# A change to a kernel

A Trainium2 kernel in raw Bass. Each change is traced through the code before it is run; then its result is given, and at the end why.

## The inputs

From the reference program:

~~~python
D_MODEL = 1024
BATCH = 1
SEQ = 256
DEPTH = 2
CHUNK = 64
Q_BLOCK = 128
NORM_EPS = 1e-6
NEG_INF = -1e30
N_EVEN = (DEPTH + 1) // 2
N_ODD = DEPTH // 2
RWKV_HEAD_DIM = 64
RWKV_WIDTH = D_MODEL // 2
RWKV_HEADS = RWKV_WIDTH // RWKV_HEAD_DIM
DECAY_LORA = 64
ICLR_LORA = 64
GATE_LORA = 160
RWKV_GN_EPS = 1e-5 * RWKV_HEAD_DIM
RWKV_SPLITS = (RWKV_WIDTH, 2 * RWKV_WIDTH, 3 * RWKV_WIDTH,
               3 * RWKV_WIDTH + DECAY_LORA, 3 * RWKV_WIDTH + DECAY_LORA + ICLR_LORA)
RWKV_COLS = 3 * RWKV_WIDTH + DECAY_LORA + ICLR_LORA + GATE_LORA
S5_WIDTH = D_MODEL - RWKV_WIDTH
S5_GROUP = 16
S5_GROUPS = S5_WIDTH // S5_GROUP
S5_STATE = 64
S5_DT_MIN = 1e-3
S5_DT_MAX = 1e-1
IN_COLS = RWKV_COLS + S5_WIDTH
MIX_WIDTH = RWKV_WIDTH + S5_WIDTH
DIFF_HEAD_DIM = 64
DIFF_V_DIM = 2 * DIFF_HEAD_DIM
DIFF_HEADS = D_MODEL // DIFF_V_DIM
DIFF_WIDTH = DIFF_HEADS * DIFF_V_DIM
MEM_LEN = 256
MEM_HEADS = 4
MEM_HEAD_DIM = D_MODEL // MEM_HEADS
D_FF = 2816
N_EXPERTS = 8
TOP_K = 2
def setup_inputs(seed=0):
    out = dict(first_inputs(seed))
    for name, value in second_inputs(seed + 1).items():
        if name != "x":
            out[name + "_2"] = value
    return out
def setup_inputs(seed=0):
    import zlib
    import numpy as np
    out = dict(_drawn_inputs(seed))
    spreads = {}
    factors = {'norm_xattn': 4.277,
     'norm_mem': 3.4,
     'xa_q_gain': 3.645,
     'xa_k_gain': 3.684,
     'rw_k_k': 7.463,
     's5_lam_re': 200.0,
     's5_b_glu': 2.719,
     'da_lam_q1': 25.817,
     'q_norm_2': 3.664,
     'conv_b_2': 5.832,
     'da_q_gain': 4.366,
     'da_k_gain': 4.727,
     'da_lam_k2': 4.632,
     'da_sub_gain': 4.121,
     'moe_b_router': 16.68}
    for name, (base, spread) in spreads.items():
        noise = np.random.default_rng([zlib.crc32(name.encode()), seed]).standard_normal(out[name].shape)
        drawn = base * np.exp(spread * noise) if base else spread * noise
        out[name] = jnp.asarray(drawn.astype(out[name].dtype))
    for name, factor in factors.items():
        out[name] = (out[name] * factor).astype(out[name].dtype)
    return out
~~~

## The kernel

This version passes the check below. Parts that the changes do not touch are left out, as marked.

~~~python
from contextlib import ExitStack
import numpy as np
import concourse.bass as bass
from concourse import mybir
F32 = mybir.dt.float32
F32R = mybir.dt.float32r
ALU = mybir.AluOpType
ACT = mybir.ActivationFunctionType
AX_X = mybir.AxisListType.X
P = 128
T = 256
TT = T // P
D = 1024
DT = D // P
EPS = 1e-6
LAMBDA_INIT = 0.8 - 0.6 * float(np.exp(-0.3))
RING = 7
# ... lines 18 to 20 left out
N_EXPERTS = 8
D_FE = 3584
ET = D_FE // P
RW = 512
NCH = T // 64
# ... lines 26 to 30 left out
def const_arrays():
# ... lines 32 to 44 left out
    c["slots"] = np.tile(np.arange(T, dtype=f), (P, 1))
# ... lines 46 to 55 left out
    half = 16
# ... lines 57 to 73 left out
class Signal:
    def __init__(self, sem):
        self.sem, self.base, self.total = sem, 0, 0
    def tick(self, n=1):
        self.total += n
        return n
    def at(self, n):
        return self.base + n
class Chunk:
    def __init__(self, slot, use, src, dst, pos):
        self.slot, self.use, self.src, self.dst, self.pos = slot, use, src, dst, pos
        self.release = None
def build(nc, ins, out, stop):
    with ExitStack() as ctx:
# ... lines 88 to 97 left out
        col = sb("col", 5 * P)
        ident = sb("ident", P)
# ... lines 100 to 105 left out
        bank = [ctx.enter_context(nc.psum_tensor(f"bank{i}", [P, 512], F32)) for i in range(8)]
        EPS_COL, ZERO_COL, GN_COL, RS_COL, NLAM, ONE_COL, HALFPI = range(7)
        used = [0]
        def take(*shape):
            n = int(np.prod(shape))
            v = scratch[:, used[0]:used[0] + n]
            used[0] += n
            assert used[0] <= SCRATCH, used[0]
            names = " ".join(f"a{k}" for k in range(len(shape)))
            if len(shape) == 1:
# ... lines 116 to 121 stand in the diff
        def release(mark=0):
            used[0] = mark
        fence = sig("fence")
# ... lines 125 to 127 left out
        block = ctx.enter_context(nc.Block())
# ... lines 129 to 133 left out
                def _(eng):
                    eng.drain().then_inc(fence.sem, 1)
                    eng.wait_ge(fence.sem, n)
# ... lines 137 to 203 left out
        act_own, dve_own = sig("act_own"), sig("dve_own")
# ... lines 205 to 209 left out
        at = [0]
        def vec(name, src, n, w=P, rep=1):
# ... lines 212 to 241 left out
        at[0] = 2 * P
# ... lines 243 to 247 left out
        for a, n, off, w, src in loads:
# ... lines 249 to 256 left out
        def setup():
            tables = take(5, P)
            xrow, mrow = take(TT, D), take(TT, D)
            sq = take(TT, D)
            stat = take(8)
            consts_in, rows_in, vectors_in = sig("consts_in"), sig("rows_in"), sig("vectors_in")
            turned, moved, cleared = sig("turned"), sig("moved"), sig("cleared")
            @block.gpsimd
            def _(pool):
                pool.memset(tables, 0.0).then_inc(cleared.sem, cleared.tick())
                pool.memset(ones[:], 1.0).then_inc(cleared.sem, cleared.tick())
                for c, v in ((EPS_COL, EPS), (ZERO_COL, 0.0), (GN_COL, 1e-5 * 64), (RS_COL, 9 * LN2), (ONE_COL, 1.0)):
                    pool.memset(misc[:, c:c + 1], v).then_inc(cleared.sem, cleared.tick())
            @block.scalar
            def _(act):
                act.dma_start(ident[:], ins["c_ident"]).then_inc(consts_in.sem, consts_in.tick(16))
                act.dma_start(half_ones[:], ins["c_half_ones"]).then_inc(consts_in.sem, consts_in.tick(16))
                act.dma_start(xrow, ins["x"][0].rearrange("(t p) d -> p t d", p=P)).then_inc(rows_in.sem, rows_in.tick(16))
                act.dma_start(mrow, ins["mem"][0].rearrange("(t p) d -> p t d", p=P)).then_inc(rows_in.sem, rows_in.tick(16))
# ... lines 276 to 279 left out
                act.wait_ge(rows_in.sem, rows_in.at(32))
                act.wait_ge(cleared.sem, cleared.at(7))
                for t in range(TT):
                    act.activation(sq[:, t], mrow[:, t], ACT.Square, accum_out=stat[:, t:t + 1])\
# ... lines 284 to 287 left out
                ordered(act, act_own, act.activation(stat[:, 4:6], stat[:, 2:4], ACT.Exp, scale=-0.5))
                for t in range(TT):
                    act.activation(mrow[:, t], mrow[:, t], ACT.Copy, scale=stat[:, 4 + t:5 + t])\
                       .then_inc(moved.sem, moved.tick())
# ... lines 292 to 321 stand in the diff
            rows = take(TT, D)
            turned, moved, stored = sig("turned"), sig("moved"), sig("stored")
            @block.tensor
            def _(pe):
                for n in range(DT * TT):
                    t, m = divmod(n, DT)
                    if n >= 4:
                        pe.wait_ge(moved.sem, moved.at(n - 3))
                    pe.transpose(bank[n % 4][:, 0:P], h[:, m, t * P:(t + 1) * P], ident[:])\
                      .then_inc(turned.sem, turned.tick())
            @block.vector
            def _(dve):
                for n in range(DT * TT):
                    t, m = divmod(n, DT)
                    dve.wait_ge(turned.sem, turned.at(n + 1))
                    dve.tensor_copy(rows[:, t, m * P:(m + 1) * P], bank[n % 4][:, 0:P])\
                       .then_inc(moved.sem, moved.tick())
            @block.scalar
            def _(act):
                for t in range(TT):
                    act.wait_ge(moved.sem, moved.at(DT * (t + 1)))
                    act.dma_start(out[0, t * P:(t + 1) * P, :], rows[:, t]).then_inc(stored.sem, stored.tick(16))
                act.wait_ge(stored.sem, stored.at(32))
        def norm(x, groups, div, gain, dst, summer=None, eps=EPS_COL, floor=None, work=None, fence=True):
# ... lines 346 to 408 left out
        def norm_model(x, name, layer, dst, fence=True):
# ... lines 410 to 415 left out
            def _(pe):
                marks.extend(stream(pe, tiles, x, nk, copied, banks))
            @(block.scalar if by == "act" else block.vector)
            def _(eng):
                for n, (_, _, m) in enumerate(tiles):
                    eng.wait_ge(tiles_done.sem, marks[n])
                    evac(eng, n, banks[n % len(banks)][0:m, 0:T]).then_inc(copied.sem, copied.tick())
            end_phase()
        def project_rows(x, nk, parts, dst, banks=None):
# ... lines 425 to 456 left out
        def attend(items):
# ... lines 458 to 465 left out
            turned, moved, mixed, stored = sig("turned"), sig("moved"), sig("mixed"), sig("out_copied")
# ... lines 467 to 501 left out
            def _(dve):
                for i in range(N + 1):
                    if i < N:
                        it = items[i]
                        nk = it["nk"]
                        for c in range(C):
                            dve.wait_ge(scored.sem, scored.at(C * i + c + 1))
                            src = bank[(i % 2) * 2 + c][:, 0:nk]
                            sm = small[:, i % 2, 4 * c:4 * c + 4]
                            if biased:
# ... lines 512 to 516 left out
                                src = s[:, i % 2, c, 0:nk]
# ... lines 518 to 539 left out
            def _(act):
                act.preload_act_table_set(LN_EXP)
                for i in range(N + 2):
                    if i < N:
                        nk = items[i]["nk"]
                        for c in range(C):
# ... lines 546 to 548 left out
                            src = s[:, i % 2, c, 0:nk] if biased else bank[(i % 2) * 2 + c][:, 0:nk]
# ... lines 550 to 575 left out
            def _(dve):
                for t in range(DT):
                    dve.tensor_scalar(xm[:, t], memn[:, t], colv("norm_mem", 1, l * DT + t), None, ALU.mult)\
                       .then_inc(scaled.sem, scaled.tick())
            norm_model(h, "norm_xattn", l, x, fence=False)
            @block.tensor
            def _(pe):
                pe.wait_ge(scaled.sem, scaled.at(DT))
# ... lines 584 to 644 left out
            def _(pe):
                for t in range(DT):
                    pe.wait_ge(squared.sem, squared.at(t + 1))
                    mm = pe.matmul(bank[6][:, 0:T], ones[:], sq[:, t], start=t == 0, stop=t == DT - 1)
                mm.then_inc(summed.sem, summed.tick())
# ... lines 650 to 692 left out
            def _(pool):
                for i in range(FT):
                    pool.wait_ge(acts_hi.sem, acts_hi.at(i + 1))
                    pool.tensor_tensor(acts[:, 1, i], prod[:, i % 2], acts[:, 0, i].bitcast(F32), ALU.subtract)\
                        .then_inc(acts_lo.sem, acts_lo.tick())
        def swiglu():
# ... lines 699 to 709 left out
            def free(pe, n):
                i = 2 * (n // 4 - 1) + n % 2
                s_ = gated if n % 4 < 2 else multiplied
# ... lines 713 to 748 left out
        def add_down(value, dst=None):
            dst = h if dst is None else dst
            @block.vector
            def _(dve):
                dve.wait_ge(tiles_done.sem, value)
                for b in range(4):
                    two = dst[:, 2 * b:2 * b + 2]
                    src = bank[4 + b][:, :].rearrange("p (a b) -> p a b", a=2)
# ... lines 757 to 764 left out
            def _(dve):
                for t in range(DT):
                    dve.wait_ge(normed.sem, normed.at(t + 1))
                    dve.tensor_tensor(h[:, t], h[:, t], y[:, t], ALU.add)
            end_phase()
        def load_const(dst, name, where=None):
            s_ = sig("consts_in")
            @block.scalar
            def _(act):
                act.dma_start(dst, ins[name]).then_inc(s_.sem, s_.tick(16))
# ... lines 775 to 785 left out
            def _(pool):
                pool.memset(kz, 0.0)
            @block.vector
            def _(dve):
                for i, (a, b) in enumerate((("da_lam_q1", "da_lam_k1"), ("da_lam_q2", "da_lam_k2"))):
                    dve.tensor_tensor(lam[:, i:i + 1], colv(a), colv(b), ALU.mult)\
                       .then_inc(lam_ready.sem, lam_ready.tick())
                dve.tensor_scalar(misc[:, 8:9], colv("da_sub_gain"), 1.0 - LAMBDA_INIT, None, ALU.mult)
            @block.tensor
            def _(pe):
                pe.wait_ge(lam_ready.sem, lam_ready.at(2))
                pe.matmul(bank[5][:, 0:2], ones[:], lam[:, 0:2], start=True, stop=True)\
                  .then_inc(summed_lam.sem, summed_lam.tick())
            @block.scalar
            def _(act):
                act.wait_ge(summed_lam.sem, summed_lam.at(1))
                act.activation(lam[:, 2:4], bank[5][:, 0:2], ACT.Exp).then_inc(lam_ready.sem, lam_ready.tick())
                act.wait_ge(consts_in.sem, consts_in.at(16))
            @block.vector
            def _(dve):
                dve.wait_ge(lam_ready.sem, lam_ready.at(3))
                ordered(dve, dve_own, dve.tensor_tensor(lam[:, 4:5], lam[:, 3:4], lam[:, 2:3], ALU.subtract))
                dve.tensor_scalar(misc[:, NLAM:NLAM + 1], lam[:, 4:5], -LAMBDA_INIT, None, ALU.add)
# ... lines 809 to 820 left out
            def _(dve):
                for c in range(2):
                    r = slice(64 * c, 64 * c + 64)
                    dve.tensor_copy(kz[r, :, c, :], k[r])
# ... lines 825 to 873 left out
            def _(act):
                act.wait_ge(ready.sem, ready.at(1))
                act.dma_start(board, vec_[0:6, :]).then_inc(boarded.sem, boarded.tick(16))
                act.wait_ge(boarded.sem, boarded.at(16))
                diagonals = bass.AP(board.tensor, 0, [[1, P], [384, 6], [1, T]])
                act.dma_start(hank, diagonals).then_inc(boarded.sem, boarded.tick(16))
            end_phase()
            release(mark)
        def hybrid(l):
# ... lines 883 to 900 left out
            def _(pool):
                pool.memset(akz, 0.0)
                pool.memset(fkz, 0.0)
            @block.vector
            def _(dve):
                dve.tensor_copy(sel[0:6], ident[0:6, 0:6, None].to_broadcast([6, 6, T]))
            @block.scalar
            def _(act):
                act.wait_ge(consts_in.sem, consts_in.total)
# ... lines 910 to 943 left out
            def _(pe):
                for k in range(DT):
                    mm = pe.matmul(bank[0][0:6, 0:T], cf[1].dst[:, k, P:P + 6], x[:, k], start=k == 0, stop=k == DT - 1)
                mm.then_inc(tiles_done.sem, tiles_done.tick())
                cf[1].release = (tiles_done.sem, tiles_done.total)
# ... lines 949 to 951 left out
            def _(dve):
                dve.wait_ge(tiles_done.sem, got)
                ordered(dve, dve_own, dve.tensor_scalar(z[r6], bank[0][r6, 0:T], colv("b_f", 1, l)[r6], None, ALU.add))
                dve.scalar_tensor_tensor(out=az[r6], in0=z[r6], scalar=-1.0, in1=z[r6], op0=ALU.mult, op1=ALU.max)\
                   .then_inc(ready.sem, ready.tick())
            @block.scalar
            def _(act):
                act.wait_ge(ready.sem, ready.at(1))
                ordered(act, act_own, act.activation(lz[r6], az[r6], ACT.Exp, scale=-1.0))
                act.activation(az[r6], lz[r6], ACT.Ln, bias=misc[r6, ONE_COL:ONE_COL + 1])\
                   .then_inc(ready.sem, ready.tick())
# ... lines 963 to 978 left out
            turned, rotated = sig("turned"), sig("rotated")
# ... lines 980 to 994 left out
            def _(act):
                act.wait_ge(tiles_done.sem, got2)
                for t in range(TT):
                    act.activation(mv[:, t], bank[t][:, 0:T], ACT.Copy)
# ... lines 999 to 1037 left out
        def conv_ffn(l):
# ... lines 1039 to 1056 left out
            def _(act):
                for n in range(NT + 2):
                    i = 2 * (n // 4) + n % 2
                    if n < NT:
                        act.wait_ge(tiles_done.sem, marks[n])
                        if n >= 4:
                            s_ = gelu if n % 4 < 2 else multiplied
# ... lines 1064 to 1119 left out
        def s5(hn, yb):
# ... lines 1121 to 1155 left out
            def _(pool):
                pool.memset(wide, 0.0).then_inc(zeroed.sem, zeroed.tick())
                pool.memset(ct, 0.0).then_inc(zeroed.sem, zeroed.tick())
# ... lines 1159 to 1173 left out
            def _(act):
                act.wait_ge(ready.sem, ready.at(2))
                act.activation(mag, t0, ACT.Exp).then_inc(act_own.sem, act_own.tick())
                act.activation(sinw[:, :, 0], th, ACT.Sin).then_inc(act_own.sem, act_own.tick())
                act.activation(k1, s_h, ACT.Sin).then_inc(ready.sem, ready.tick())
            @block.vector
            def _(dve):
# ... lines 1181 to 1206 left out
                spread, turned, filled = sig("s5_spread"), sig("turned"), sig("s5_filled")
# ... lines 1208 to 1227 left out
            spread, turned, filled = sig("s5_spread"), sig("turned"), sig("s5_filled")
# ... lines 1229 to 1244 left out
            def _(act):
# ... lines 1246 to 1251 left out
                for i in range(2):
                    act.wait_ge(turned.sem, turned.at(9 + i))
                    src = bank[4 + i][:, :].rearrange("p (a b) -> p a b", a=4)
# ... lines 1255 to 1284 left out
            def _(dve):
                def o(i_):
                    ordered(dve, dve_own, i_)
                for j in range(S):
                    b = j % 2
                    src = bank[b][:, :].rearrange("p (a b) -> p a b", a=2)
# ... lines 1291 to 1316 left out
            def _(act):
                act.activation(u, u, ACT.Gelu_apprx_tanh)
# ... lines 1319 to 1323 left out
            def _(dve):
                dve.tensor_tensor(yb, u, sg, ALU.mult)
            end_phase()
            release(mark)
        def rwkv(hn, ya):
# ... lines 1329 to 1352 left out
            def _(dve):
                dve.tensor_scalar(om[:, 0:16], colv("mu", 16), -1.0, 1.0, ALU.mult, ALU.add)\
                   .then_inc(shifted.sem, shifted.tick())
                dve.tensor_scalar(om[:, 16:20], colv("rw_k_a", 4), -1.0, 1.0, ALU.mult, ALU.add)
            @block.gpsimd
            def _(pool):
                pool.memset(kz, 0.0)
                pool.memset(bz, 0.0)
            @block.tensor
            def _(pe):
                marks.extend(stream(pe, tiles, hn, DT, shifted, bank[0:4], 1))
# ... lines 1364 to 1376 left out
            def _(dve):
                for n, (d, j) in enumerate(dsts):
                    m = tiles[n][2]
                    dve.wait_ge(based.sem, based.at(n + 1))
                    dve.scalar_tensor_tensor(out=d[0:m, j, 1:T], in0=bank[n % 4][0:m, 0:T - 1],
                                             scalar=colv("mu", 1, n)[0:m], in1=d[0:m, j, 1:T], op0=ALU.mult,
                                             op1=ALU.add).then_inc(shifted.sem, shifted.tick())
            end_phase()
            @block.scalar
            def _(act):
                act.activation(lo[0:64, 0], lo[0:64, 0], ACT.Tanh)
                act.activation(lo[:, 2], lo[:, 2], ACT.Sigmoid)
                act.activation(lo[0:32, 3], lo[0:32, 3], ACT.Sigmoid)
# ... lines 1390 to 1408 left out
            def _(act):
                for n in range(12):
                    part, j = divmod(n, 4)
                    act.wait_ge(raised.sem, raised.at(n + 1))
                    src = bank[n % 4][:, 0:T]
                    if part < 2:
                        i_ = act.activation((ld, a)[part][:, j], src, ACT.Sigmoid, bias=colv(("rw_w0", "rw_a0")[part], 1, j))
                    else:
                        i_ = act.activation(g[:, j], src, ACT.Copy)
                    i_.then_inc(taken.sem, taken.tick())
            @block.vector
            def _(dve):
                for j in range(4):
                    dve.tensor_scalar(kk[:, j], k[:, j], colv("rw_k_k", 1, j), None, ALU.mult)
# ... lines 1423 to 1426 left out
            turned = sig("turned")
# ... lines 1428 to 1467 left out
            def _(act):
                act.wait_ge(ready.sem, ready.at(1))
                act.activation(el, cum, ACT.Exp).then_inc(act_own.sem, act_own.tick())
                act.activation(ei, cum, ACT.Exp, scale=-1.0).then_inc(act_own.sem, act_own.tick())
                act.wait_ge(act_own.sem, act_own.total)
                act.wait_ge(ready.sem, ready.at(2))
                act.activation(tmp, tmp, ACT.Exp).then_inc(ready.sem, ready.tick())
            @block.tensor
            def _(pe):
                pe.wait_ge(ready.sem, ready.at(2))
                for j in range(4):
                    pe.matmul(bank[j][:, 0:T], half_ones[:], a[:, j], start=True, stop=True)\
                      .then_inc(summed.sem, summed.tick())
# ... lines 1481 to 1485 left out
            def _(pe):
                for n in range(3 * NCH):
                    src, cc = (kf, bf, v)[n // NCH], n % NCH
# ... lines 1489 to 1494 left out
            def _(act):
                for n in range(3 * NCH):
                    act.wait_ge(turned.sem, turned.at(n + 1))
                    act.activation((kct, bct, vt)[n // NCH][0:64, n % NCH], bank[n % 4][0:64, :], ACT.Copy,
                                   scale=-1.0 if n // NCH == 1 else 1.0).then_inc(copied.sem, copied.tick())
                act.wait_ge(consts_in.sem, consts_in.total)
# ... lines 1501 to 1503 left out
            xt = take(NCH, 8, 64)
# ... lines 1505 to 1542 left out
            def _(dve):
# ... lines 1544 to 1546 left out
                for n in range(5 * NCH + 2):
# ... lines 1548 to 1553 left out
                    if n >= 2:
# ... lines 1555 to 1557 left out
                        for dst, b in ((xx[top, cc], bank[2 + k_ % 2]), (xt[top, cc], bank[4 + k_ % 2])):
                            i_ = dve.tensor_tensor(dst, dst, b[top, :].rearrange("p (h s) -> p h s", h=8), ALU.subtract)
# ... lines 1560 to 1607 left out
            def _(pool):
                pool.memset(state, 0.0).then_inc(s_ready.sem, s_ready.tick())
            @block.tensor
            def _(pe):
                for cc in range(NCH):
                    pe.wait_ge(s_ready.sem, s_ready.at(cc + 1))
                    for hd in range(8):
                        j, s, half = hd // 2, slice(hd * 64, hd * 64 + 64), slice(hd % 2 * 64, hd % 2 * 64 + 64)
# ... lines 1616 to 1631 left out
                    for hd in range(8):
                        j, s, half = hd // 2, slice(hd * 64, hd * 64 + 64), slice(hd % 2 * 64, hd % 2 * 64 + 64)
# ... lines 1634 to 1639 left out
            def _(act):
                for cc in range(NCH):
                    act.wait_ge(w_made.sem, w_made.at(cc + 1))
                    act.activation(wu[top, 0], bank[0][top, :], ACT.Copy).then_inc(w_ready.sem, w_ready.tick())
# ... lines 1644 to 1646 left out
                    act.activation(wu[top, 1], bank[1][top, :], ACT.Copy).then_inc(u_ready.sem, u_ready.tick())
                    act.wait_ge(o_made.sem, o_made.at(cc + 1))
                    act.activation(ot[:, :, cc * 64:cc * 64 + 64], bank[2][:, 0:T].rearrange("p (j s) -> p j s", j=4),
                                   ACT.Copy).then_inc(o_ready.sem, o_ready.tick())
            @block.vector
            def _(dve):
                for cc in range(NCH):
                    dve.wait_ge(s_made.sem, s_made.at(cc + 1))
                    dve.wait_ge(o_made.sem, o_made.at(cc + 1))
                    for q in range(2):
# ... lines 1657 to 1660 left out
                        i_ = dve.tensor_tensor(
                            old, st[rows], bank[3][rows, :].rearrange("p (j two s) -> p j two s", j=4, two=2)[:, :, q],
                            ALU.add)
                        if q:
                            i_.then_inc(s_ready.sem, s_ready.tick())
# ... lines 1666 to 1669 left out
            def _(pe):
                for j in range(4):
                    pe.matmul(bank[j][:, 0:T], half_ones[:], ot[:, j], start=True, stop=True)\
                      .then_inc(summed.sem, summed.tick())
            @block.vector
            def _(dve):
                for j in range(4):
                    dve.wait_ge(summed.sem, summed.at(j + 1))
                    dve.scalar_tensor_tensor(out=ot[:, j], in0=bank[j][:, 0:T], scalar=-1.0 / 64, in1=ot[:, j],
                                             op0=ALU.mult, op1=ALU.add)
# ... lines 1680 to 1682 left out
            def _(dve):
                for j in range(4):
                    ordered(dve, dve_own, dve.scalar_tensor_tensor(out=ot[:, j], in0=ot[:, j], scalar=colv("rw_ln_b", 1, j),
                                                                   in1=bonus[:, j], op0=ALU.add, op1=ALU.add))
                dve.tensor_tensor(ya, ot, g, ALU.mult)
# ... lines 1688 to 1690 left out
        def moe():
            E = N_EXPERTS
            mark = used[0]
            xt = take(TT, D)
# ... lines 1695 to 1707 stand in the diff
            load_const(row_b[0:1], "moe_b_router")
            turned, copied, routed, chosen, placed = (sig(n) for n in ("turned", "copied", "routed", "chosen", "placed"))
            @block.tensor
            def _(pe):
                pe.wait_ge(consts_in.sem, consts_in.total)
                for t in range(TT):
                    for k in range(DT):
                        pe.matmul(bank[4 + t][:, 0:E], x[:, k, t * P:(t + 1) * P], wr[:, k], start=k == 0, stop=False)
                    pe.matmul(bank[4 + t][:, 0:E], ones[0:1, :], row_b[0:1, :], start=False, stop=True)\
                      .then_inc(routed.sem, routed.tick())
                for n in range(4):
                    t, half = divmod(n, 2)
                    for m in range(4):
                        mm = pe.transpose(bank[n][:, m * P:(m + 1) * P], x[:, 4 * half + m, t * P:(t + 1) * P], ident[:])
                    mm.then_inc(turned.sem, turned.tick())
# ... lines 1723 to 1731 left out
            def _(act):
                act.wait_ge(consts_in.sem, consts_in.total)
                for n in range(4):
                    t, half = divmod(n, 2)
                    act.wait_ge(turned.sem, turned.at(n + 1))
# ... lines 1737 to 1741 left out
            def _(dve):
# ... lines 1743 to 1760 left out
                dve.tensor_tensor(pick, one, two, ALU.add).then_inc(chosen.sem, chosen.tick())
# ... lines 1762 to 1775 left out
            to_slot, to_token = take(TT, T), take(TT, T)
            gt, sg, ye = take(TT, T), take(2, T), take(TT, D)
            both = used[0]
            xg, acts = take(DT, T), take(ET, T)
            release(both)
            xg_parts = take_parts("xg_parts", 2, DT, P)
# ... lines 1782 to 1807 left out
            multiplied_own = sig("moe_slots_made")
            gathered, fetched, one_hot, gate_in, gate_out = (
# ... lines 1810 to 1813 left out
            tokens_lo, acts_turned, acts_hi, acts_lo = (
                sig(n) for n in ("moe_tokens_lo", "moe_acts_turned", "moe_acts_hi", "moe_acts_lo"))
            per = {gathered: 8, fetched: 8, one_hot: 1, gate_in: 1, gate_out: 1, gated: ET, multiplied: ET,
                   y_out: 1, mixed: 4, added: 4, tiles_done: PER, weights_hi: NC, weights_lo: NC, tokens_lo: 8,
                   acts_turned: ET // 2, acts_hi: ET // 2, acts_lo: ET // 2}
            def wait(eng, s_, e, n):
                eng.wait_ge(s_.sem, e * per[s_] + (s_.base + n))
            def chunk_in(eng, e, m):
                s_ = m % RING
                eng.wait_ge(landed[s_].sem, e * (16 * per_slot) + 16 * (use0[s_] + m // RING + 1))
            def crowded(eng, e):
                return eng.value_load(crowd[0:1, bass.ds(e, 1)].bitcast(mybir.dt.int32), min_val=0, max_val=1)
            def products_in_parts(pe, e):
                for half in range(2):
# ... lines 1828 to 1834 stand in the diff
                    mm = pe.transpose(bank[4][:, t * P:(t + 1) * P], to_token[:, t, 0:P], ident[:])
                mm.then_inc(gate_in.sem, 1)
                wait(pe, tokens_lo, e, 8)
                def turn(i):
                    wait(pe, multiplied, e, 2 * i + 2)
                    if i >= 2:
                        wait(pe, acts_lo, e, i - 1)
                    for q in range(2):
                        mm = pe.transpose(bank[6 + i % 2][:, q * P:(q + 1) * P], prod[:, i % 2, q * P:(q + 1) * P],
                                          ident[:])
                    mm.then_inc(acts_turned.sem, 1)
                for m in range(ET):
                    i = m // 2
                    wait(pe, weights_lo, e, m + 1)
                    if i >= 2:
                        wait(pe, multiplied, e, 2 * (i - 1))
# ... lines 1851 to 1857 left out
                wait(pe, gate_out, e, 1)
                for i in range(ET // 2):
                    m = ET + i
                    wait(pe, weights_lo, e, m + 1)
                    wait(pe, acts_lo, e, i + 1)
                    w = [v_[:, m % AHEAD].rearrange("p (a b) -> p a b", a=2) for v_ in (weight_hi, weight_lo)]
                    for kk in range(2):
                        k = 2 * i + kk
                        for half in range(2):
                            mm = three(pe, bank[4 + half][:, :], [acts_parts[:, c_, k] for c_ in range(2)],
                                       [v_[:, kk, half * 512:(half + 1) * 512] for v_ in w], k == 0,
# ... lines 1869 to 1871 left out
                        turn(ET // 2 - 1)
            def expert_products(pe, e):
                W, ST = T, TT
                for m in range(DT):
# ... lines 1876 to 1890 stand in the diff
                    for q in range(2):
                        m = i // 2 * 2 + q
                        if i % 2 == 0:
                            chunk_in(pe, e, m)
                        for k in range(DT):
                            mm = pe.matmul(bank[2 * i % 4 + q][:, 0:W], views[m][:, k, i % 2 * P:(i % 2 + 1) * P],
                                           xg[:, k, 0:W], start=k == 0, stop=k == DT - 1)
                        mm.then_inc(tiles_done.sem, 1)
                wait(pe, gate_out, e, 1)
                for i in range(ET // 2):
                    m = ET + i
                    wait(pe, multiplied, e, 2 * i + 2)
# ... lines 1903 to 1912 left out
            def back_to_tokens(pe, e, ST):
                wait(pe, y_out, e, 1)
# ... lines 1915 to 1922 left out
            def _(pe):
                with pe.Fori(0, E) as e:
                    wait(pe, one_hot, e, 1)
# ... lines 1926 to 1932 left out
            def copies_in_parts(act, e):
                def upper(m):
                    chunk_in(act, e, m)
                    act.activation(weight_hi[:, m % AHEAD], ring[:, m % RING], ACT.Copy).then_inc(weights_hi.sem, 1)
                upper(0)
                upper(1)
# ... lines 1939 to 1945 stand in the diff
                wait(act, gate_in, e, 1)
                act.activation(gt[:, 0], bank[4][:, 0:T], ACT.Copy).then_inc(gate_out.sem, 1)
                for m in range(NC):
                    i = m // 2
                    wait(act, tiles_done, e, marks[m])
                    if m < ET and m % 2 == 0:
                        if i >= 2:
                            wait(act, multiplied, e, 2 * (i - 1))
# ... lines 1954 to 1956 left out
                    if m % 2 == 0 and 0 < i <= ET // 2:
                        j = i - 1
                        wait(act, acts_turned, e, j + 1)
                        act.activation(acts_parts[:, 0, 2 * j:2 * j + 2],
                                       bank[6 + j % 2][:, 0:256].rearrange("p (a b) -> p a b", b=P), ACT.Copy)\
                           .then_inc(acts_hi.sem, 1)
            def expert_copies(act, e):
                W, ST = T, TT
                act.drain().then_inc(weights_hi.sem, NC)
# ... lines 1966 to 1972 stand in the diff
                for i in range(ET):
                    wait(act, tiles_done, e, 2 * i + 1)
                    if i >= 2:
                        wait(act, multiplied, e, i - 1)
                    act.activation(sg[:, i % 2, 0:W], bank[2 * i % 4][:, 0:W], ACT.Silu).then_inc(gated.sem, 1)
            def copy_result(act, e, ST):
                wait(act, tiles_done, e, PER)
                for s_ in range(ST):
                    for half in range(2):
                        last_ = act.activation(ye[:, s_, half * 512:(half + 1) * 512], bank[4 + 2 * s_ + half][:, :],
                                               ACT.Copy)
# ... lines 1984 to 1994 left out
            def rests_in_parts(dve, e):
                def lower(m):
                    wait(dve, weights_hi, e, m + 1)
                    dve.tensor_tensor(weight_lo[:, m % AHEAD], ring[:, m % RING],
                                      weight_hi[:, m % AHEAD].bitcast(F32), ALU.subtract).then_inc(weights_lo.sem, 1)
                lower(0)
                lower(1)
# ... lines 2002 to 2008 stand in the diff
                for m in range(NC):
                    i = m // 2
                    if m < ET and m % 2:
                        wait(dve, tiles_done, e, marks[m])
                        wait(dve, gated, e, 2 * i + 2)
                        if i >= 2:
                            wait(dve, acts_turned, e, i - 1)
# ... lines 2016 to 2019 left out
                    if m % 2 == 0 and 0 < i <= ET // 2:
                        j = i - 1
                        wait(dve, acts_hi, e, j + 1)
# ... lines 2023 to 2026 left out
            def expert_products_of_gates(dve, e):
                W = T
                dve.drain().then_inc(tokens_lo.sem, 8)
                dve.drain().then_inc(acts_lo.sem, ET // 2)
                for i in range(ET):
                    wait(dve, tiles_done, e, 2 * i + 2)
                    wait(dve, gated, e, i + 1)
                    dve.tensor_tensor(acts[:, i, 0:W], bank[2 * i % 4 + 1][:, 0:W], sg[:, i % 2, 0:W], ALU.mult)\
                       .then_inc(multiplied.sem, 1)
                    if i % 2:
                        dve.sem_inc(weights_lo.sem, 2)
# ... lines 2038 to 2058 stand in the diff
                                          h[:, 2 * b:2 * b + 2], ALU.add).then_inc(added.sem, 1)
# ... lines 2060 to 2066 stand in the diff
                    sp.wait_ge(freed, value)
                sp.dma_start(views[m], srcs[m](e)).then_inc(landed[m % RING].sem, 16)
            def loads(sp, last):
                split = weights_lo.sem
                for m in range(RING):
                    load(sp, 0, m, *last[m])
                with sp.Fori(2, E + 1) as count:
                    e = count - 2
                    for m in range(RING, NC):
                        ahead = m + (m == ET - 1)
                        load(sp, e, m, split, None if m == ET else e * NC + (free_base + ahead - RING + 1))
# ... lines 2078 to 2098 left out
        def _(sp):
            last = [(None, None)] * RING
            for c in plan:
# ... lines 2102 to 2106 left out
                sp.dma_start(c.dst, c.src).then_inc(landed[c.slot].sem, 16)
                last[c.slot] = c.release
NAMES = """x mem norm_mix norm_xattn norm_mem norm_ffn xa_w_q xa_w_kv xa_q_gain xa_k_gain xa_w_o hy_w_in rw_mu rw_w0
rw_w_up rw_a0 rw_a_up rw_g_up rw_k_k rw_k_a rw_r_k rw_ln_w rw_ln_b s5_lam_re s5_lam_im s5_log_dt s5_b_re s5_b_im
s5_c_re s5_c_im s5_d s5_w_glu s5_b_glu hy_w_out ff_w_gate ff_w_up ff_w_down da_w_qkv da_q_gain da_k_gain da_lam_q1
da_lam_k1 da_lam_q2 da_lam_k2 da_sub_gain da_w_o moe_w_router moe_b_router moe_w_gate moe_w_up moe_w_down rel_bias_2
ln_mix_pre_2 ln_mix_post_2 ln_ffn_pre_2 ln_ffn_post_2 w_in_2 b_f_2 q_norm_2 kv_norm_2 w_uq_2 w_ukv_2 w_o_2 w_up_2
conv_w_2 conv_b_2 w_down_2""".split()
STOP = None
def kernel(**inputs):
    import concourse.bacc as bacc
    from concourse.bass_utils import run_bass_kernel_spmd
    nc = bacc.Bacc("TRN2", target_bir_lowering=False, num_devices=1)
    arrays, args = {}, {}
    given = [(n, np.ascontiguousarray(inputs[n])) for n in NAMES]
    given += [("c_" + n, np.ascontiguousarray(a)) for n, a in const_arrays().items()]
# ... lines 2123 to 2127 left out
    build(nc, args, out, STOP)
    r = run_bass_kernel_spmd(nc, [arrays], core_ids=[0])
    return r.results[0]["out_0"]
~~~

## The check

Each version is built for the chip and then run in the instruction-level simulator with its race detector on. The run must end, and the outputs must be finite and agree with the reference within bounds. A version can fail by a data race, a semaphore race, a deadlock, NaN or inf, wrong values, a read of memory that it has not written, or a refusal by the build. The simulator fills memory that was never written with NaN and refuses most reads of bytes that still belong to an earlier tile. The race detector takes semaphore waits and drains, with what follows from them, as order. Queue order serves between TensorE's matmuls and transposes, except in the row-tile case below; on another engine it does not order a compute instruction's write after an earlier compute instruction's read, whatever the distance. It also counts as data races, when nothing orders them, two engines on one PSUM bank and 32-partition quadrant, reads included; two matmuls from different row tiles of one tiling mode into one bank and quadrant; and two Pool instructions in which different Q7 cores both read or both write the same 16 partitions, the cores being counted from each operand's start partition. A wait on an engine's compute instruction covers its earlier compute instructions. Most reads of SBUF or PSUM bytes last written under another tensor's name are refused, padding included.

## Change 1, to the kernel above

~~~diff
--- before.py
+++ after.py
@@ -116,6 +116,7 @@
                 return v
             return v.rearrange(f"p ({names}) -> p {names}", **{f"a{k}": shape[k] for k in range(len(shape))})
         def take_parts(name, *shape):
+            used[0] += -used[0] % 8
             start = used[0]
             take(*shape)
             return nc.alloc_sbuf_tensor_at(name, [P, *shape], F32R, offset=scratch_at + 4 * start)
@@ -292,30 +293,32 @@
             @block.tensor
             def _(pe):
                 pe.wait_ge(consts_in.sem, consts_in.at(32))
+                pe.wait_ge(rows_in.sem, rows_in.at(32))
+                for i, src in enumerate((xrow, mrow)):
+                    if i:
+                        pe.wait_ge(moved.sem, moved.at(2))
+                    for m in range(DT):
+                        n = i * DT + m
+                        if n >= 4:
+                            pe.wait_ge(dve_own.sem, dve_own.at(n - 3))
+                        for t in range(TT):
+                            mm = pe.transpose(bank[n % 4][:, t * P:(t + 1) * P], src[:, t, m * P:(m + 1) * P], ident[:])
+                        mm.then_inc(turned.sem, turned.tick())
                 pe.wait_ge(vectors_in.sem, vectors_in.total)
                 for n in range(5):
-                    pe.transpose(bank[n][:, 0:P], tables[:, n], ident[:]).then_inc(turned.sem, turned.tick())
-                pe.wait_ge(rows_in.sem, rows_in.at(32))
-                pe.wait_ge(moved.sem, moved.at(2))
-                for i, src in enumerate((xrow, mrow)):
-                    for m in range(DT):
-                        n = i * DT + m
-                        b = bank[5 + n % 3]
-                        if n >= 3:
-                            pe.wait_ge(dve_own.sem, dve_own.at(5 + n - 2))
-                        for t in range(TT):
-                            mm = pe.transpose(b[:, t * P:(t + 1) * P], src[:, t, m * P:(m + 1) * P], ident[:])
-                        mm.then_inc(turned.sem, turned.tick())
-            @block.vector
-            def _(dve):
-                for n in range(5):
-                    dve.wait_ge(turned.sem, turned.at(n + 1))
-                    dve.tensor_copy(col[:, n * P:(n + 1) * P], bank[n][:, 0:P]).then_inc(dve_own.sem, dve_own.tick())
+                    if n == 4:
+                        pe.wait_ge(dve_own.sem, dve_own.at(2 * DT))
+                    pe.transpose(bank[(4 + n) % 8][:, 0:P], tables[:, n], ident[:]).then_inc(turned.sem, turned.tick())
+            @block.vector
+            def _(dve):
                 for i, dst in enumerate((h, memn)):
                     for m in range(DT):
                         n = i * DT + m
-                        dve.wait_ge(turned.sem, turned.at(6 + n))
-                        dve.tensor_copy(dst[:, m], bank[5 + n % 3][:, 0:T]).then_inc(dve_own.sem, dve_own.tick())
+                        dve.wait_ge(turned.sem, turned.at(n + 1))
+                        dve.tensor_copy(dst[:, m], bank[n % 4][:, 0:T]).then_inc(dve_own.sem, dve_own.tick())
+                for n in range(5):
+                    dve.wait_ge(turned.sem, turned.at(2 * DT + n + 1))
+                    dve.tensor_copy(col[:, n * P:(n + 1) * P], bank[(4 + n) % 8][:, 0:P])
             end_phase()
             release()
         def finish():
@@ -1695,13 +1698,18 @@
             slots, before = take(T), take(P)
             wr, lg, row_b = take(DT, E), take(TT, E), take(E)
             eq, one, two, two_l = (take(TT, E) for _ in range(4))
-            pick, gates, place = take(TT, E), take(TT, E), take(TT, E)
+            pick_, gates_, place_ = take(TT, E + 1), take(TT, E + 1), take(TT, E + 1)
+            pick, gates, place = (v_[:, :, 0:E] for v_ in (pick_, gates_, place_))
             count, crowd = take(E), take(E)
             top = take(8, TT)
             routing = used[0]
             x = take(DT, T)
             norm_model(h, "norm_ffn", 1, x)
             consts_in = sig("consts_in")
+            @block.gpsimd
+            def _(pool):
+                for v_ in (pick_, gates_, place_):
+                    pool.memset(v_[:, :, E:E + 1], 0.0)
             load_const(slots, "c_slots")
             load_const(before, "c_before")
             load_const(wr, "router_view")
@@ -1828,7 +1836,7 @@
                     for q in range(4):
                         m = 4 * half + q
                         for t in range(TT):
-                            mm = pe.matmul(bank[half][:, q * P:(q + 1) * P], xt[:, t, m * P:(m + 1) * P],
+                            mm = pe.matmul(bank[6 + half][:, q * P:(q + 1) * P], xt[:, t, m * P:(m + 1) * P],
                                            to_slot[:, t, 0:P], start=t == 0, stop=t == TT - 1)
                     mm.then_inc(gathered.sem, 4)
                 for t in range(TT):
@@ -1876,15 +1884,16 @@
                     if m >= 4:
                         wait(pe, fetched, e, m - 3)
                     for t in range(TT):
-                        mm = pe.matmul(bank[m % 4][:, 0:W], xt[:, t, m * P:(m + 1) * P], to_slot[:, t, 0:W],
+                        mm = pe.matmul(bank[4 + m % 4][:, 0:W], xt[:, t, m * P:(m + 1) * P], to_slot[:, t, 0:W],
                                        start=t == 0, stop=t == TT - 1)
                     mm.then_inc(gathered.sem, 1)
+                wait(pe, fetched, e, DT)
                 for s_ in range(ST):
                     for t in range(TT):
                         mm = pe.transpose(bank[4][:, s_ * T + t * P:s_ * T + (t + 1) * P],
                                           to_token[:, t, s_ * P:(s_ + 1) * P], ident[:])
                 mm.then_inc(gate_in.sem, 1)
-                wait(pe, fetched, e, DT)
+                wait(pe, tokens_lo, e, 8)
                 for i in range(ET):
                     if i >= 2:
                         wait(pe, multiplied, e, i - 1)
@@ -1939,7 +1948,7 @@
                 for half in range(2):
                     wait(act, gathered, e, 4 * half + 4)
                     act.activation(xg_parts[:, 0, 4 * half:4 * half + 4],
-                                   bank[half][:, :].rearrange("p (a b) -> p a b", b=P), ACT.Copy)\
+                                   bank[6 + half][:, :].rearrange("p (a b) -> p a b", b=P), ACT.Copy)\
                        .then_inc(fetched.sem, 4)
                 for m in range(2, AHEAD):
                     upper(m)
@@ -1966,7 +1975,7 @@
                 act.drain().then_inc(acts_hi.sem, ET // 2)
                 for m in range(DT):
                     wait(act, gathered, e, m + 1)
-                    act.activation(xg[:, m, 0:W], bank[m % 4][:, 0:W], ACT.Copy).then_inc(fetched.sem, 1)
+                    act.activation(xg[:, m, 0:W], bank[4 + m % 4][:, 0:W], ACT.Copy).then_inc(fetched.sem, 1)
                 wait(act, gate_in, e, 1)
                 act.activation(gt[:, 0:ST], bank[4][:, 0:ST * T].rearrange("p (a b) -> p a b", b=T), ACT.Copy)\
                    .then_inc(gate_out.sem, 1)
@@ -2002,7 +2011,7 @@
                 for half in range(2):
                     wait(dve, fetched, e, 4 * half + 4)
                     fs = slice(4 * half, 4 * half + 4)
-                    dve.tensor_tensor(xg_parts[:, 1, fs], bank[half][:, :].rearrange("p (a b) -> p a b", b=P),
+                    dve.tensor_tensor(xg_parts[:, 1, fs], bank[6 + half][:, :].rearrange("p (a b) -> p a b", b=P),
                                       xg_parts[:, 0, fs].bitcast(F32), ALU.subtract).then_inc(tokens_lo.sem, 4)
                 for m in range(2, AHEAD):
                     lower(m)
@@ -2038,21 +2047,27 @@
                 for i in range(ET // 2):
                     wait(dve, tiles_done, e, 2 * ET + i + 1)
                     dve.sem_inc(weights_lo.sem, 1)
-            @block.vector
-            def _(dve):
+            def make_slots(dve, e, ahead):
+                for t in range(TT):
+                    dve.tensor_scalar(to_slot[:, t], slots, place_[:, t, bass.ds(e + ahead, 1)],
+                                      pick_[:, t, bass.ds(e + ahead, 1)], ALU.is_equal, ALU.mult)\
+                       .then_inc(multiplied_own.sem, 1)
+                dve.wait_ge(multiplied_own.sem, e * 2 + (multiplied_own.base + 2 + 2 * ahead))
+                for t in range(TT):
+                    i_ = dve.tensor_scalar(to_token[:, t], to_slot[:, t], gates_[:, t, bass.ds(e + ahead, 1)], None,
+                                           ALU.mult)
+                i_.then_inc(one_hot.sem, 1)
+            @block.vector
+            def _(dve):
+                make_slots(dve, 0, 0)
                 with dve.Fori(0, E) as e:
-                    for t in range(TT):
-                        dve.tensor_scalar(to_slot[:, t], slots, place[:, t, bass.ds(e, 1)], pick[:, t, bass.ds(e, 1)],
-                                          ALU.is_equal, ALU.mult).then_inc(multiplied_own.sem, 1)
-                    dve.wait_ge(multiplied_own.sem, e * 2 + (multiplied_own.base + 2))
-                    for t in range(TT):
-                        i_ = dve.tensor_scalar(to_token[:, t], to_slot[:, t], gates[:, t, bass.ds(e, 1)], None, ALU.mult)
-                    i_.then_inc(one_hot.sem, 1)
                     many = crowded(dve, e)
                     with dve.If(many == 1):
                         expert_products_of_gates(dve, e)
                     with dve.Else():
                         rests_in_parts(dve, e)
+                    wait(dve, gate_in, e, 1)
+                    make_slots(dve, e, 1)
                     for b in range(4):
                         wait(dve, mixed, e, b + 1)
                         dve.tensor_tensor(h[:, 2 * b:2 * b + 2], bank[b][:, :].rearrange("p (a b) -> p a b", a=2),
@@ -2060,7 +2075,7 @@
                     wait(dve, added, e, 4)
             per[multiplied_own] = 2
             for s_, n in per.items():
-                s_.tick(E * n)
+                s_.tick((E + (s_ in (multiplied_own, one_hot))) * n)
             free_base = weights_lo.base
             def load(sp, e, m, freed, value):
                 if value is not None:
~~~

### Trace

1. Hunks in order.
- `take_parts`: rounds `used[0]` up to 8 words.
- `setup`: x and mem transposes go first in banks 0-3, and the five tables follow in banks 4-7 and 0. `turned` and `dve_own` are renumbered, and the `col` copies lose their increment.
- `moe` head: `pick_`, `gates_`, `place_` have nine columns, with eight-column views. A Pool memset fills column 8.
- `products_in_parts`, `copies_in_parts`, `rests_in_parts`: the gather moves from banks 0,1 to 6,7.
- `expert_products`, `expert_copies`: the gather moves from banks 0-3 to 4-7. The `fetched` wait moves up and a `tokens_lo` wait is added.
- Vector loop: `make_slots` runs once before the loop, then for e+1 ahead of the adds of e.
- Tick totals: `multiplied_own` and `one_hot` count E+1 rounds.

2. Alignment. The three arrays grow from 16 to 18 words each, 6 words together, so later scratch offsets are no longer multiples of 8 words. The rounding restores that relative to `scratch_at`. Growth is at most a few words per `take_parts`; the total cannot be held against the limit, because `SCRATCH` is left out. Shifted F32 views still start on 4 bytes, which the Trainium skill's SBUF page requires of an operand. `xg` and `xg_parts` overlap as before, two words apart; each path writes its own name before reading.

3. Setup on PE. n=0..3 write banks 0..3. n=4 waits `dve_own.at(1)`, copy 0, the reader of bank 0. n=8 (i=1, m=0) waits `moved.at(2)`, both scaled mrow halves, and `dve_own.at(5)`, copy 4, again bank 0. n=15 waits for 12, copy 11, bank 3. Each writer waits for exactly the previous reader.

4. Setup tables. n=0..3 write banks 4..7, untouched so far. n=4 writes bank 0 after `dve_own.at(16)`, all sixteen copies. `turned` reaches 21; DVE waits for 1..16 for h and memn, then 17..21 for `col`. PE's `vectors_in` wait still precedes every read of `tables`. Could a later reader of `col` miss the unsignalled copies? `end_phase()` follows; its printed part has `eng.drain().then_inc(fence.sem, 1)` and a wait. Closed by that fence. PE waits on DVE only for copies whose transposes are already issued, so no cycle arises.

5. Column 8. `pool.memset(v_[:, :, E:E + 1], 0.0)` writes SBUF from partition 0 each time, with disjoint destinations, so no Q7 core crosses another's partitions. Reads use `bass.ds(e + ahead, 1)`: index 0 before the loop, then 1..8. Nine columns hold index 8. Is the memset ordered before the read at e=7? The phase end between routing and the expert loop lies in left-out lines 1762-1775. The loop needs one there anyway, since `x` is released and other engines' routing results are reused, but the line cannot be quoted. The views are legal strided operands in the printed `dve.tensor_tensor(pick, one, two, ALU.add)`. Left-out uses that merge the t and expert dimensions would matter, and cannot be judged.

6. `make_slots` counts. Before the loop: two increments, wait base+2; `one_hot` becomes 1. At e=0, ahead=1: wait base+4, `one_hot` 2. At e=3: 6+base+4 = base+10, after 2+8 increments. At e=7: base+18, and `one_hot` 9. The ticks give 18 and 9, so later bases agree. PE's `wait(pe, one_hot, e, 1)` asks base+e+1, met by the round for e. At e=7 the last round multiplies by pick 0, is finite and is read by no expert.

7. Overwriting `to_slot` and `to_token` early. Readers of round e are the gather matmuls and the gate transposes; `gate_in` is incremented on the last transpose on both paths. DVE executes `wait(dve, gate_in, e, 1)` before `make_slots(dve, e, 1)`. The Trainium skill's TensorE page says matmuls complete in program order, so the gather is covered too. DVE's own earlier read of `to_slot` (making `to_token`) is covered through `one_hot`, PE, `gate_in`. Does `back_to_tokens` need them? The gate data is copied into `gt`, which ACT rewrites only after `gate_in` of e+1, behind PE's earlier matmuls. Within a round, `multiplied_own` orders the read of `to_slot` after its writes.

8. The lost order: `one_hot` for e+1 used to imply the adds of e, which read banks 0..3. Now PE may gather e+1 while those adds run. Gather banks are 6,7 or 4-7 and the gate uses bank 4; none is read by the adds. Who protects banks 0-3 afterwards? Both products wait `tokens_lo` e,8 before their main loops. In parts, that count comes from DVE instructions after `wait(dve, added, e, 4)` of the previous trip; when crowded, from `dve.drain().then_inc(tokens_lo.sem, 8)`, also after it. The adds are finished first.

9. Were banks 4-7 free at the gather of e+1? `back_to_tokens` for e begins with `wait(pe, y_out, e, 1)`, so ACT's copies of banks 4.. are done. After a parts expert, banks 6,7 were last read by ACT for `acts_hi` and DVE for `acts_lo`; PE waited `acts_lo` up to i+1 = 14 before the last down product. No reader remains.

10. Inside a parts expert. ACT reads bank 6 after `gathered` 4, DVE after `fetched` 4; ACT then reads bank 7 and DVE follows after 8. ACT and DVE never meet in a bank. `turn(0)` writes bank 6 after `tokens_lo` 8, hence after DVE's reads of both banks. The gate is in bank 4, and `gate_out` is awaited before the down products. The bank lines 1851-1857 are left out, but follow the `tokens_lo` wait.

11. Inside a crowded expert. m=0..3 write banks 4..7; m=4 waits `fetched` 1, m=7 waits 4. Then `fetched` 8 precedes the transposes filling bank 4, which held m=0 and m=4. This moved wait closes a conflict with ACT's copy of m=4. `gate_out` again precedes the down products. DVE issues its `tokens_lo` drain before its first `tiles_done` wait, so PE cannot block there.

12. Deadlock over the trip: DVE at the end of e waits `gate_in` e, raised before the product loops, then `mixed` e. PE can reach `mixed` e without anything from `make_slots` e+1. PE in e+1 stops at `tokens_lo`, which DVE raises after the adds. ACT needs only `landed`, `gathered`, `gate_in` and later counts. No cycle. RAW on h between experts stays closed by `wait(dve, added, e, 4)`.

13. Weighing. No printed line yields a race, hang or wrong index. The riskiest new access is PE's product matmuls of e+1 into banks 0-3 beside the adds of e; `wait(pe, tokens_lo, e, 8)` on both paths closes it. Residual risk lies in left-out uses of the strided `pick`, `gates`, `place` and in the unseen scratch limit. The forecast is a pass.

Verdict before the run: it passes the check (chance of passing: 83 in 100).

### Result

The version passed the check.

## Why change 1 passed

A near version failed with a data race:

~~~text
PsumBankConflict: PSUM bank conflict (core 0): PE WRITE(bank0) and the earlier DVE READ(bank0) both use PSUM bank 0, partitions 0-31, and nothing orders them: the earlier instruction is DVE instruction #135 and engine PE is only synchronized with DVE instructions through #134.
Prior Instruction I-3729 : DVE TensorTensor wait:S[moe_mixed]>=R[DVE_tmp_3726] out=[dt.float32@h_set:[[2048, 128], [1, 512]]] in=[dt.float32@bank0_set:[[512, 128], [1, 512]], dt.float32@h_set:[[2048, 128], [1, 512]]] op=AluOpType.add  update:S[moe_added]++1
[cut]
~~~

From that version to this one (the hunks that bear on the fault; one other is left out):

~~~diff
--- before.py
+++ after.py
@@ -1837,5 +1837,5 @@
                         m = 4 * half + q
                         for t in range(TT):
-                            mm = pe.matmul(bank[half][:, q * P:(q + 1) * P], xt[:, t, m * P:(m + 1) * P],
+                            mm = pe.matmul(bank[6 + half][:, q * P:(q + 1) * P], xt[:, t, m * P:(m + 1) * P],
                                            to_slot[:, t, 0:P], start=t == 0, stop=t == TT - 1)
                     mm.then_inc(gathered.sem, 4)
@@ -1885,7 +1885,8 @@
                         wait(pe, fetched, e, m - 3)
                     for t in range(TT):
-                        mm = pe.matmul(bank[m % 4][:, 0:W], xt[:, t, m * P:(m + 1) * P], to_slot[:, t, 0:W],
+                        mm = pe.matmul(bank[4 + m % 4][:, 0:W], xt[:, t, m * P:(m + 1) * P], to_slot[:, t, 0:W],
                                        start=t == 0, stop=t == TT - 1)
                     mm.then_inc(gathered.sem, 1)
+                wait(pe, fetched, e, DT)
                 for s_ in range(ST):
                     for t in range(TT):
@@ -1893,5 +1894,5 @@
                                           to_token[:, t, s_ * P:(s_ + 1) * P], ident[:])
                 mm.then_inc(gate_in.sem, 1)
-                wait(pe, fetched, e, DT)
+                wait(pe, tokens_lo, e, 8)
                 for i in range(ET):
                     if i >= 2:
@@ -1948,5 +1949,5 @@
                     wait(act, gathered, e, 4 * half + 4)
                     act.activation(xg_parts[:, 0, 4 * half:4 * half + 4],
-                                   bank[half][:, :].rearrange("p (a b) -> p a b", b=P), ACT.Copy)\
+                                   bank[6 + half][:, :].rearrange("p (a b) -> p a b", b=P), ACT.Copy)\
                        .then_inc(fetched.sem, 4)
                 for m in range(2, AHEAD):
@@ -1975,5 +1976,5 @@
                 for m in range(DT):
                     wait(act, gathered, e, m + 1)
-                    act.activation(xg[:, m, 0:W], bank[m % 4][:, 0:W], ACT.Copy).then_inc(fetched.sem, 1)
+                    act.activation(xg[:, m, 0:W], bank[4 + m % 4][:, 0:W], ACT.Copy).then_inc(fetched.sem, 1)
                 wait(act, gate_in, e, 1)
                 act.activation(gt[:, 0:ST], bank[4][:, 0:ST * T].rearrange("p (a b) -> p a b", b=T), ACT.Copy)\
@@ -2011,5 +2012,5 @@
                     wait(dve, fetched, e, 4 * half + 4)
                     fs = slice(4 * half, 4 * half + 4)
-                    dve.tensor_tensor(xg_parts[:, 1, fs], bank[half][:, :].rearrange("p (a b) -> p a b", b=P),
+                    dve.tensor_tensor(xg_parts[:, 1, fs], bank[6 + half][:, :].rearrange("p (a b) -> p a b", b=P),
                                       xg_parts[:, 0, fs].bitcast(F32), ALU.subtract).then_inc(tokens_lo.sem, 4)
                 for m in range(2, AHEAD):
~~~

The change makes the slots of expert e+1 before the adds of expert e. `one_hot` therefore no longer tells PE that the Vector engine has finished `dve.tensor_tensor(h[:, 2 * b:2 * b + 2], bank[b]...`, which reads banks 0 to 3.

The near version kept the gathers in `bank[half]` and `bank[m % 4]`. Its message names a PE write to bank 0 against the earlier `moe_added` TensorTensor read of bank0, with PE synchronized only through the DVE instruction before it. The pair is thus the first add and, likely, a gather matmul of the next expert; the PE instruction is cut off.

Here the gathers use `bank[6 + half]` and `bank[4 + m % 4]`, which the adds do not read. The crowded path also gets `wait(pe, tokens_lo, e, 8)` before its products return to banks 0 to 3; the parts path already had that wait. Both sources of that count follow the previous trip's adds: DVE's own `wait(dve, added, e, 4)`, then the lower parts or `dve.drain().then_inc(tokens_lo.sem, 8)`. The moved `wait(pe, fetched, e, DT)` keeps the gate transposes off bank 4 until ACT has copied it.

The deciding rule, that two engines on one bank and quadrant need an order, comes from the check and from the Trainium skill's PSUM page.

On a chip. No chip run of this version is shown, and a pass in the simulator leaves that open.

The trace in hindsight. The forecast was right, and steps 8, 9 and 11 decided it: they found the lost `one_hot` order and the lines that replace it. Recounted: `multiplied_own` ends at 18 and `one_hot` at 9, `turned` at 21, column index at most 8 of nine columns, six extra words.

Step 5 rested on left-out lines for the memset order and for other uses of the strided views, step 2 for the scratch limit, and step 10 for the product banks in lines 1851-1857. Step 9 leaned on the left-out end of `copy_result`. The pass settles the scratch limit at the build, by the assert in `take`; the doubts about order it settles for the simulator only.

To carry over. When work for the next loop trip is moved ahead of the step that frees PSUM banks, check which order its semaphore used to imply, then find for each bank the wait that now separates the old reader from the next writer, on both branches.
